# A change to a kernel

A Trainium2 kernel in raw Bass. Each change is traced through the code before it is run; then its result is given, and at the end why.

## The inputs

From the reference program:

~~~python
D_MODEL = 1024
BATCH = 1
SEQ = 256
DEPTH = 1
HEAD_DIM = 64
FOX_HEADS = D_MODEL // 2 // HEAD_DIM
RWKV_HEADS = D_MODEL // 2 // HEAD_DIM
FOX_WIDTH = FOX_HEADS * HEAD_DIM
RWKV_WIDTH = RWKV_HEADS * HEAD_DIM
D_MIX = FOX_WIDTH + RWKV_WIDTH
Q_BLOCK = 128
RMS_EPS = 1e-6
LNX_EPS = 64e-5
DECAY_LORA = max(32, int(round(1.8 * D_MODEL ** 0.5 / 32)) * 32)
ICLR_LORA = max(32, int(round(1.8 * D_MODEL ** 0.5 / 32)) * 32)
GATE_LORA = max(32, int(round(0.6 * D_MODEL ** 0.8 / 32)) * 32)
FOX_SPLITS = [FOX_WIDTH, FOX_WIDTH, FOX_WIDTH, FOX_WIDTH, FOX_HEADS, FOX_HEADS, FOX_HEADS]
RWKV_SPLITS = [RWKV_WIDTH, RWKV_WIDTH, RWKV_WIDTH, DECAY_LORA, ICLR_LORA, GATE_LORA]
FOX_COLS = sum(FOX_SPLITS)
RWKV_COLS = sum(RWKV_SPLITS)
D_IN_PROJ = FOX_COLS + RWKV_COLS
FORGET_BIAS_MEAN = 3.0
N_EXPERTS = 64
N_GROUPS = 8
TOPK_GROUPS = 4
TOP_K = 6
D_EXPERT = 256
D_SHARED = 256
ROUTED_SCALE = 2.5
EXPERT_BLOCK = 256
GROUP_HEADS = 4
N_GROUPS_2 = 4
N_IN = sum(IN_SIZES)
def setup_inputs(seed=0):
    out = dict(first_inputs(seed))
    for name, value in second_inputs(seed + 1).items():
        if name != "x":
            out[name + "_2"] = value
    return out
def setup_inputs(seed=0):
    import zlib
    import numpy as np
    out = dict(_drawn_inputs(seed))
    spreads = {}
    factors = {'fox_qn_g': 3.002,
     'fox_kn_g': 3.23,
     'rw_decay_up': 12.095,
     'mlstm_norm_2': 3.22,
     'hgrn_norm_2': 3.206,
     'ffn_conv_b_2': 8.0,
     'fox_on_g': 3.223,
     'rw_lnx_g': 3.026,
     'rw_lnx_b': 5.112}
    for name, (base, spread) in spreads.items():
        noise = np.random.default_rng([zlib.crc32(name.encode()), seed]).standard_normal(out[name].shape)
        drawn = base * np.exp(spread * noise) if base else spread * noise
        out[name] = jnp.asarray(drawn.astype(out[name].dtype))
    for name, factor in factors.items():
        out[name] = (out[name] * factor).astype(out[name].dtype)
    return out
~~~

## The kernel

This version passes the check below. Parts that the changes do not touch are left out, as marked.

~~~python
import math
from contextlib import ExitStack
import concourse.bass as bass
# ... lines 4 to 9 stand in the diff
P = 128
T = 2
D = 1024
KT = D // P
BANK = 512
# ... lines 15 to 18 left out
DECAY_R, ICLR_R, GATE_R = 64, 64, 160
RW_COLS = 3 * W1 + DECAY_R + ICLR_R + GATE_R
EXPERTS, GROUPS, TOP_GROUPS, TOP_K = 64, 8, 4, 6
# ... lines 22 to 27 stand in the diff
(M_Q, M_K, M_V, M_O) = (i * GW for i in range(4))
M_I, M_F = 4 * GW, 4 * GW + GH
(C_B, C_C, C_H, A_Q, A_K, A_V, H_Q, H_F, H_I, H_G) = (4 * GW + 2 * GH + i * GW for i in range(10))
# ... lines 31 to 41 left out
def shape_constants():
    row = np.arange(P)[:, None]
# ... lines 44 to 51 left out
    strict, incl = f(row < col), f(row <= col)
    c["wkv_mask"] = f(np.concatenate([strict, incl, strict, incl], 1))
    lv = []
    for level in range(LEVELS):
        n = 1 << level
        lv.append(((row // (2 * n)) == (col // (2 * n))) & ((row // n) % 2 == 1) & ((col // n) % 2 == 0))
    c["level"] = f(np.concatenate(lv, 1))
# ... lines 59 to 64 stand in the diff
    c["tril_strict"] = f(row > col)
    lt, span = [], []
    for level in range(LEVELS):
        n = 1 << level
        lt.append(lv[level].T)
        same = (row // (2 * n)) == (col // (2 * n))
        up_r, up_c = (row // n) % 2 == 1, (col // n) % 2 == 1
# ... lines 72 to 97 left out
def build(nc, A, consts, out):
    def load_cols(name, lo, n):
        return A[name].rearrange("(k p) n -> p k n", p=P)[:, :, lo:lo + n]
    def bcast(ap1d):
        return bass.AP(ap1d.tensor, ap1d.offset, [[0, P], [1, ap1d.shape[-1]]])
# ... lines 103 to 108 stand in the diff
        RING = 2
        ring = sb("ring", [P, RING, KT * BANK + BANK])
        x = sb("x", [P, T, D])
        xn = sb("xn", [P, T, D])
        xT = sb("xT", [P, KT, T * P])
        mod = sb("mod", [P, 3, D])
        gain = sb("gain", [P, 2, D])
        small = sb("small", [P, 64])
        ones = sb("ones", [1, P])
        cst = {}
        for name in CONST_0:
            cst[name] = sb("c_" + name, list(consts[name].shape))
        tmp = sb("tmp", [P, D])
        silu_c = sb("silu_c", [P, KT, P])
        ones_pp = sb("ones_pp", [P, P])
        SH, SC, GT = range(3)
# ... lines 125 to 129 left out
        gate_up = sb("gate_up", [P, 2, BANK], rw_stack)
# ... lines 131 to 181 left out
        rel = sb("rel", [BUCKETS + 1, GH], p2_stack)
        for name in CONST_2:
            cst[name] = sb("c_" + name, list(consts[name].shape), p2_stack)
# ... lines 185 to 203 stand in the diff
        ms = sb("ms", [P, 28, T * GH], mix_stack)
        e_row = sb("e_row", [GH, 2, T * P], mix_stack)
        qT2 = sb("qT2", [P, 2, T * P], mix_stack)
# ... lines 207 to 239 left out
        bank = [ctx.enter_context(nc.psum_tensor(f"bank{i}", [P, BANK], F32)) for i in range(8)]
        w_full = [sem(f"w_full{i}") for i in range(RING)]
        w_used = sem("w_used")
# ... lines 243 to 246 left out
        sc_mm = sem("sc_mm")
        sc_evac = sem("sc_evac")
# ... lines 249 to 287 left out
        u_evac = sem("u_evac")
        state_ready = sem("state_ready")
        y_ready = sem("y_ready")
# ... lines 291 to 304 stand in the diff
        rel_made = sem("rel_made")
        rel_mm = sem("rel_mm")
        rel_copied = sem("rel_copied")
# ... lines 308 to 339 left out
        def job(kind, w, lo, n, kt=KT, bias=None):
            dst = lambda slot: ring[:, slot, 0:kt * n].rearrange("p (k n) -> p k n", k=kt)
# ... lines 342 to 348 left out
        for which, h in ADA_FIRST:
# ... lines 350 to 352 left out
        for lo, n in FOX_JOBS + RW_JOBS:
            job("in", "w_in", lo, n)
        for which, h in ADA_GATE:
            job("ada", "ada_w", which * D + h * BANK, BANK, bias="ada_b")
        for which, h in ADA_FIRST:
# ... lines 358 to 362 left out
        for lo in range(0, IN2, BANK):
# ... lines 364 to 369 left out
        for i in range(FF_JOBS):
            job("ffn", "w_ffn_in_2", i * 256, 256)
            dst = lambda slot, lo=0: ring[:, slot, 0:KT * BANK].rearrange("p (k n) -> p k n", k=KT)[:, :, lo:lo + 256]
# ... lines 373 to 390 left out
        J_IN2 = J_GATE2 + 2
# ... lines 392 to 398 left out
        def after(j, t=0):
# ... lines 400 to 407 left out
        SC_FOX = 1
        SC_LORA = SC_FOX + HEADS
# ... lines 410 to 416 stand in the diff
        SC_X = SC_HG + 3 * (LEVELS + 1)
        TP_H2 = TP_Y + 4
# ... lines 419 to 429 left out
        def slot(h):
# ... lines 431 to 434 left out
        block = ctx.enter_context(nc.Block())
        @block.sync
        def _(sp):
            def stream(first, last):
                for j in range(first, last):
                    if j >= RING:
                        sp.wait_ge(w_used, j - RING + 1)
# ... lines 442 to 460 stand in the diff
            sp.wait_ge(store_done, 16)
        @block.scalar
        def _(act):
            chain = [0]
            def link(ins):
                chain[0] += 1
                ins.then_inc(act_chain, 1)
                act.wait_ge(act_chain, chain[0])
            rstd_n = [0]
            def rstd(dst, src):
                rstd_n[0] += 1
                act.wait_ge(inv_var, rstd_n[0])
                act.activation(dst, src, ACT.Sqrt).then_inc(rstd_done, 1)
            def lin_copy(j, t, dst):
                act.wait_ge(lin_mm, after(j, t))
                act.activation(dst, bank[outputs[(j, t)] % 2][:, 0:jobs[j][2]], ACT.Copy).then_inc(lin_evac, 1)
# ... lines 477 to 481 left out
            act.dma_start(small[:, 0:KT], A["c"]).then_inc(c_loaded, 16)
            act.dma_start(x[:, :, :], A["x"].rearrange("(t p) d -> p t d", p=P)).then_inc(x_loaded, 16)
            act.dma_start(gain[:, 0, :], bcast(A["norm1_g"])).then_inc(gain_loaded[0], 16)
            act.dma_start(gain[:, 1, :], bcast(A["norm2_g"])).then_inc(gain_loaded[1], 16)
            for name in CONST_0 + CONST_1:
                act.dma_start(cst[name][:, :], consts[name]).then_inc(const_loaded, 16)
            for i, name in enumerate(("fox_qn_g", "fox_kn_g", "fox_on_g")):
                act.dma_start(fxp[:, i, :], bcast(A[name])).then_inc(par_loaded, 16)
            act.dma_start(forget_b[:, :], bcast(A["fox_forget_b"])).then_inc(par_loaded, 16)
            act.dma_start(mu[:, :], bcast(A["rw_mu"])).then_inc(par_loaded, 16)
            for i, name in enumerate(("rw_w0", "rw_a0", "rw_k_k", "rw_k_a", "rw_r_k", "rw_lnx_g", "rw_lnx_b")):
                act.dma_start(rwp[:, i, :], bcast(A[name])).then_inc(par_loaded, 16)
            act.dma_start(lora_up[0:DECAY_R, :], A["rw_decay_up"]).then_inc(par_loaded, 16)
            act.dma_start(lora_up[DECAY_R:P, :], A["rw_iclr_up"]).then_inc(par_loaded, 16)
            act.dma_start(gate_up[:, 0, :], A["rw_gate_up"][0:P, :]).then_inc(par_loaded, 16)
            act.dma_start(gate_up[0:GATE_R - P, 1, :], A["rw_gate_up"][P:GATE_R, :]).then_inc(par_loaded, 16)
            act.wait_ge(c_loaded, 16)
            act.activation(small[:, KT:2 * KT], small[:, 0:KT], ACT.Silu).then_inc(silu_done, 1)
# ... lines 500 to 544 left out
            for t in range(T):
                act.wait_ge(sc_mm, SC_CUM + t + 1)
# ... lines 547 to 552 left out
            act.wait_ge(sc_mm, SC_CUM + 3)
            act.activation(ws[:, 2, 0:4], bank[6 + (SC_CUM + 2) % 2][:, 0:4], ACT.Exp).then_inc(rw_exp, 1)
            for t in range(T):
                act.wait_ge(u_mm, 3 * t + 1)
                act.activation(rhs_u[:, 0, :], bank[2][:, :], ACT.Copy).then_inc(u_evac, 1)
                act.wait_ge(u_mm, 3 * t + 2)
                act.activation(rhs_u[:, 1, :], bank[3][:, :], ACT.Copy).then_inc(u_evac, 1)
                act.wait_ge(u_mm, 3 * t + 3)
                act.activation(y_rw[:, t, :], bank[2][:, :], ACT.Copy).then_inc(u_evac, 1)
            rstd(ws[:, 1, :], ws[:, 0, :])
# ... lines 563 to 568 stand in the diff
            for i, name in enumerate(ROWS):
                act.dma_start(rows2[:, i, :], bcast(A[name])).then_inc(p2_loaded, 16)
            for i in range(3):
                act.dma_start(rows2[:, 3 + i, :], bcast(A["sconv_w_2"][i])).then_inc(p2_loaded, 16)
            act.dma_start(conv_w[:, :, :], A["ffn_conv_w_2"]).then_inc(p2_loaded, 16)
            act.dma_start(conv_b[:, :], A["ffn_conv_b_2"]).then_inc(p2_loaded, 16)
            act.wait_ge(rel_made, 1)
            act.dma_start(rel[0:BUCKETS, :], A["rel_bias_2"]).then_inc(p2_loaded, 16)
            for name in CONST_2:
                act.dma_start(cst[name][:, :], consts[name]).then_inc(p2_loaded, 16)
            rstd(small[:, 18:20], small[:, 16:18])
            act.wait_ge(x1_ready, 2)
            for h in range(2):
                lin_copy(J_GATE2 + h, 0, mod[:, GT, h * BANK:(h + 1) * BANK])
            act.wait_ge(xn_ready, 2)
            for i in range(2):
                act.dma_start(gain_of(i), bcast(A[GAINS[i]])).then_inc(p2_loaded, 16)
# ... lines 586 to 607 stand in the diff
                act.dma_start(hankel[:, h, :], bass.AP(row.tensor, row.offset, [list(row.ap[0]), [1, P], [1, 2 * P]]))\
                    .then_inc(rel_copied, 16)
            rstd(small[:, 18:20], small[:, 16:18])
            rstd(small[:, 18:20], small[:, 16:18])
            for j in range(N_IN2):
                lo, n = jobs[J_IN2 + j][1:3]
                for t in range(T):
                    lin_copy(J_IN2 + j, t, z2[:, t, lo:lo + n])
                if j == 2:
                    act.wait_ge(lin_evac, after(J_IN2 + j, 1))
# ... lines 618 to 621 left out
            act.wait_ge(lin_evac, after(J_IN2 + N_IN2 - 1, 1))
# ... lines 623 to 625 left out
            act.activation(z2[:, :, H_G:H_G + GW], z2[:, :, H_G:H_G + GW], ACT.Silu).then_inc(hg_act, 1)
# ... lines 627 to 651 left out
            for level in range(LEVELS + 1):
                n = SC_HG + 3 * level
                act.wait_ge(sc_mm, n + 1)
# ... lines 655 to 659 left out
            act.dma_start(mem[:, :, :], A["mem_2"].rearrange("(t p) d -> p t d", p=P)).then_inc(mem_loaded, 16)
# ... lines 661 to 682 left out
            for i in range(4):
                act.wait_ge(lin_mm, after(J_CO, i))
                act.activation(hbuf[:, i // 2, (i % 2) * BANK:(i % 2 + 1) * BANK],
                               bank[outputs[(J_CO, i)] % 2][:, :], ACT.Copy).then_inc(lin_evac, 1)
# ... lines 687 to 689 left out
            def ffn_silu(i):
# ... lines 691 to 693 left out
                act.activation(siluT[:, i % 2, :, :], convT[:, i % 2, :, :], ACT.Silu).then_inc(silu_ready, 1)
# ... lines 695 to 711 left out
        def _(pe):
            full = [0] * RING
# ... lines 714 to 742 left out
            def score_bank():
                n = sc_n[0]
                sc_n[0] += 1
                if n >= 2:
                    pe.wait_ge(sc_evac, n - 1)
                return bank[6 + n % 2]
# ... lines 749 to 762 left out
            xTk = lambda k, t: xT[:, k, t * P:(t + 1) * P]
# ... lines 764 to 823 left out
            mm.then_inc(sc_mm, 1)
            for t in range(T):
# ... lines 826 to 829 left out
                for h in range(HEADS):
# ... lines 831 to 836 left out
                    pe.matmul(b[:, 3 * P:4 * P], tt(KTT_), tt(RT_), start=True, stop=True).then_inc(sc_mm, 1)
                for g in range(2):
# ... lines 839 to 843 left out
                    mm.then_inc(sc_mm, 1)
# ... lines 845 to 879 left out
                for h in range(HEADS):
                    c = slice(h * HD, (h + 1) * HD)
                    mm = pe.matmul(bank[2][:, c], gram[:, slot(h), 2, :], V(h), start=(t == 0), stop=True,
                                   skip_group_check=True)
# ... lines 884 to 891 left out
                for h in range(HEADS):
                    c = slice(h * HD, (h + 1) * HD)
                    pe.matmul(bank[2][:, c], gram[:, slot(h), 1, :], rhs_u[:, 1, c], start=(t == 0), stop=False,
                              skip_group_check=True)
                    mm = pe.matmul(bank[2][:, c], gram[:, slot(h), 3, :], V(h), start=False, stop=True,
                                   skip_group_check=True)
                mm.then_inc(u_mm, 1)
                if t == 0:
                    b = score_bank()
                    for pair in range(4):
                        c = slice(pair * P, (pair + 1) * P)
# ... lines 903 to 905 left out
                    mm.then_inc(sc_mm, 1)
            pe.wait_ge(y_ready, 1)
            transpose_all(xn)
# ... lines 909 to 921 stand in the diff
                    mm = pe.matmul(b[:, t * EXPERTS:(t + 1) * EXPERTS], xTk(k, t), router_w[:, k, :],
                                   start=(k == 0), stop=(k == KT - 1))
# ... lines 924 to 973 stand in the diff
            pe.matmul(bank[2][0:GH, 0:3 * P], rel[:, :], cst["bucket"][:, :], start=True, stop=True).then_inc(rel_mm, 1)
            pe.wait_ge(xn_ready, 3)
            transpose_all(xn)
            pe.wait_ge(tp_evac, TP_IN2 + 4)
            for j in range(N_IN2):
                dense(J_IN2 + j, xTk, bias=True)
# ... lines 980 to 983 left out
            pe.matmul(b[:, GH:2 * GH], ones_pp[:, :], ms[:, 3, 0:GH], start=False, stop=True).then_inc(sc_mm, 1)
# ... lines 985 to 1002 left out
            def weights(h):
                pe.matmul(score_bank()[:, 0:2 * P], cst["neg_head"][:, h * P:(h + 1) * P], e_row[0:GH, 1, :],
                          start=True, stop=True).then_inc(sc_mm, 1)
                b = score_bank()
                pe.matmul(b[:, 0:2 * P], head_of(kT2, h, 0, P), head_of(qT2, h), start=True, stop=True)
                pe.matmul(b[:, 2 * P:3 * P], head_of(kT2, h, P, 2 * P), head_of(qT2, h, P, 2 * P),
                          start=True, stop=True).then_inc(sc_mm, 1)
# ... lines 1010 to 1027 left out
            def moba_scores(h):
# ... lines 1029 to 1032 left out
                pe.matmul(b[:, P:3 * P], cst["anti"][:, :], hankel[:, h, :], start=False, stop=True).then_inc(sc_mm, 1)
# ... lines 1034 to 1196 left out
            def link(ins):
                n[0] += 1
                ins.then_inc(pool_chain, 1)
                pool.wait_ge(pool_chain, n[0])
# ... lines 1201 to 1220 left out
        def _(dve):
            chain = [0]
            def link(ins):
                chain[0] += 1
                ins.then_inc(vec_chain, 1)
                dve.wait_ge(vec_chain, chain[0])
# ... lines 1227 to 1419 left out
            dve.sem_inc(sc_evac, 1)
# ... lines 1421 to 1423 left out
            for t in range(T):
# ... lines 1425 to 1427 left out
                for h in range(HEADS):
                    n = base + h
                    dve.wait_ge(sc_mm, n + 1)
                    dve.tensor_tensor(gram[:, slot(h), :, :], four(bank[6 + n % 2]),
                                      cst["wkv_mask"][:, :].rearrange("p (i c) -> p i c", i=4), ALU.mult)\
                        .then_inc(sc_evac, 1)
                for level in range(LEVELS):
                    for g in range(2):
                        hs = slice(4 * g, 4 * g + 4)
                        if level == 0:
                            n = base + HEADS + g
                            dve.wait_ge(sc_mm, n + 1)
                            link(dve.tensor_tensor(amat[:, hs, :], four(bank[6 + n % 2]), level_mask(0), ALU.mult))
                            dve.sem_inc(sc_evac, 1)
# ... lines 1442 to 1456 left out
                if t == 0:
                    n = base + HEADS + 2
                    dve.wait_ge(sc_mm, n + 1)
# ... lines 1460 to 1462 left out
                    dve.sem_inc(sc_evac, 1)
# ... lines 1464 to 1486 left out
            for j in range(2):
                for t in range(T):
# ... lines 1489 to 1491 left out
                    dve.tensor_tensor(tmp[:, 0:BANK], bank[o % 2][:, :], mod[:, GT, c], ALU.mult).then_inc(lin_evac, 1)
# ... lines 1493 to 1499 left out
            rsqrt_mean(small[:, 16:18], small[:, 16:18], D, RMS_EPS)
            dve.wait_ge(gain_loaded[1], 16)
            link(dve.scalar_tensor_tensor(mod[:, SC, :], mod[:, SC, :], 1.0, gain[:, 1, :], ALU.add, ALU.mult))
            for t in range(T):
                link(dve.scalar_tensor_tensor(xn[:, t, :], x[:, t, :], small[:, 18 + t:19 + t], mod[:, SC, :],
                                              ALU.mult, ALU.mult))
# ... lines 1506 to 1512 stand in the diff
            def top(values, n, k, mask):
                for t in range(T):
# ... lines 1515 to 1535 left out
            for t in range(T):
# ... lines 1537 to 1540 left out
                link(dve.tensor_tensor(by_group(masked[:, t, :]), by_group(sel[:, t, :]), wide(gmask), ALU.mult))
                link(dve.tensor_tensor(by_group(masked[:, t, :]), by_group(masked[:, t, :]),
                                       wide(group[:, t, 0:GROUPS]), ALU.add))
            top(masked, EXPERTS, TOP_K, picked)
            for t in range(T):
                link(dve.tensor_tensor(wts[:, t, :], score[:, t, :], picked[:, t, :], ALU.mult))
# ... lines 1547 to 1565 stand in the diff
                link(dve.tensor_tensor(x[:, t, :], x[:, t, :], tmp[:, :], ALU.add))
            dve.sem_inc(x2_ready, 1)
            FINAL, MIX_PRE, MIX_POST, MEM, CROSS_PRE, CROSS_POST, FFN_PRE, FFN_POST = range(8)
            def norm_into(dst, src, g):
# ... lines 1570 to 1593 left out
            dve.wait_ge(lin_evac, after(J_IN2 + C_H // BANK + (C_H % BANK + GW > BANK), 1))
            link(dve.tensor_tensor(conv[:, 0, :, :], z2[:, :, C_C:C_C + GW], z2[:, :, C_H:C_H + GW], ALU.mult))
            dve.sem_inc(conv_prod, 1)
            dve.wait_ge(sc_mm, SC_G2 + 1)
            link(dve.tensor_copy(ms[:, 4, :], bank[6 + SC_G2 % 2][:, 0:T * GH]))
            dve.sem_inc(sc_evac, 1)
# ... lines 1600 to 1606 left out
            def pair_copy(dst):
                dve.tensor_copy(dst[:, :, :], next_tp()[:, :].rearrange("p (i c) -> p i c", i=2)).then_inc(tp_evac, 1)
# ... lines 1609 to 1637 left out
            for h in range(GH):
                n = SC_ML + 2 * h
                dve.wait_ge(sc_mm, n + 1)
# ... lines 1641 to 1645 left out
                dve.sem_inc(sc_evac, 1)
                dve.sem_inc(d_ready, 1)
                dve.wait_ge(sc_mm, n + 2)
# ... lines 1649 to 1722 left out
            for level in range(LEVELS + 1):
# ... lines 1724 to 1742 left out
                for parity in range(2):
# ... lines 1744 to 1746 left out
                    if level < LEVELS:
                        mask = cst["level_t"][:, level * P:(level + 1) * P].unsqueeze(1).broadcast_to([P, 4, P])
                        dst = a if level == 0 else tmp[:, 0:BANK].rearrange("p (i c) -> p i c", i=4)
# ... lines 1750 to 1840 left out
def kernel(**inputs):
# ... lines 1842 to 1844 left out
    arrays, A = {}, {}
    for name in INPUTS:
# ... lines 1847 to 1859 left out
        A[name] = nc.dram_tensor("in_" + name, a.shape, mybir.dt.from_np(a.dtype), kind="ExternalInput").ap()
    consts = {}
    for name, a in shape_constants().items():
        arrays["const_" + name] = a
        consts[name] = nc.dram_tensor("const_" + name, a.shape, F32, kind="ExternalInput").ap()
# ... lines 1865 to 1868 left out
~~~

## The check

Each version is built for the chip and then run in the instruction-level simulator with its race detector on. The run must end, and the outputs must be finite and agree with the reference within bounds. A version can fail by a data race, a semaphore race, a deadlock, NaN or inf, wrong values, a read of memory that it has not written, or a refusal by the build. The simulator fills memory that was never written with NaN and refuses most reads of bytes that still belong to an earlier tile.

## Change 1, to the kernel above

~~~diff
--- before.py
+++ after.py
@@ -4,6 +4,7 @@
 import numpy as np
 from concourse import mybir
 F32 = mybir.dt.float32
+I32 = mybir.dt.int32
 ALU = mybir.AluOpType
 ACT = mybir.ActivationFunctionType
 AX = mybir.AxisListType
@@ -22,6 +23,12 @@
 GROUP_SIZE = EXPERTS // GROUPS
 D_E = 256
 ROUTED_SCALE = 2.5
+CS = 64
+TH = [CS * i for i in range(T * P // CS)]
+MAX_CHUNKS = (T * P * TOP_K + EXPERTS * (CS - 1)) // CS
+MAX_QUADS = -(-MAX_CHUNKS // 4)
+NC = 4 * MAX_QUADS + 4
+UNMATCHED = 4096.0
 GH = 4
 GW = GH * HD
 IN2 = 14 * GW + 2 * GH
@@ -59,6 +66,8 @@
     half = f((row >= P // 2) & (np.arange(2)[None, :] == 0)) + f((row < P // 2) & (np.arange(2)[None, :] == 1))
     c["halves"] = half
     c["pairs"] = f((row // HD) == (col // HD))
+    idx = np.concatenate([np.arange(NC), TH, np.arange(1, CS + 1)])[None, :] + np.zeros((P, 1))
+    c["moe_idx"] = f(np.concatenate([idx, row], 1))
     c["anti"] = f(row + col == P - 1)
     causal_t = np.where(row <= col, 0.0, MASKED)
     c["causal_t"] = f(np.concatenate([causal_t, np.zeros((P, P)), causal_t], 1))
@@ -103,6 +112,8 @@
     ctx = ExitStack()
     def sb(name, shape, stack=ctx):
         return stack.enter_context(nc.sbuf_tensor(name, shape, F32))
+    def stack_i32(stack, name, shape):
+        return stack.enter_context(nc.sbuf_tensor(name, shape, I32))
     def sem(name):
         return ctx.enter_context(nc.semaphore(name))
     with ctx:
@@ -185,19 +196,45 @@
         rel_row = sb("rel_row", [GH, 3 * P], p2_stack)
         hankel = sb("hankel", [P, GH, 2 * P], p2_stack)
         moe_stack = ExitStack()
-        SLOTS = 2
         GU_W = KT * 2 * D_E
         DN_W = (D_E // P) * D
-        ew = sb("ew", [P, SLOTS, GU_W + DN_W], moe_stack)
-        router_w = sb("router_w", [P, KT, EXPERTS], moe_stack)
-        router_b = sb("router_b", [P, EXPERTS], moe_stack)
-        score = sb("score", [P, T, EXPERTS], moe_stack)
-        sel = sb("sel", [P, T, EXPERTS], moe_stack)
-        rt = sb("rt", [P, 6, T, EXPERTS], moe_stack)
-        wts = sb("wts", [P, T, EXPERTS], moe_stack)
-        silu_g = sb("silu_g", [P, T, D_E], moe_stack)
-        act_e = sb("act_e", [P, T, D_E], moe_stack)
-        act_eT = sb("act_eT", [P, T, D_E // P, P], moe_stack)
+        gu_odd = sb("gu_odd", [P, 2, GU_W], moe_stack)
+        dn = sb("dn", [P, 4, DN_W], moe_stack)
+        moe_idx = sb("moe_idx", list(consts["moe_idx"].shape), moe_stack)
+        chunk_no, thresholds = moe_idx[:, 0:NC], moe_idx[0:EXPERTS, NC:NC + len(TH)]
+        slot_no = moe_idx[:, NC + len(TH):NC + len(TH) + CS]
+        expert_no = moe_idx[0:EXPERTS, NC + len(TH) + CS:NC + len(TH) + CS + 1]
+        taken = [0]
+        def in_gu_odd(rows, *dims):
+            n = math.prod(dims)
+            a = gu_odd[0:rows, 1, taken[0]:taken[0] + n]
+            taken[0] += n
+            assert taken[0] <= GU_W
+            return a if len(dims) == 1 else a.rearrange(("p (a b) -> p a b", "p (a b c) -> p a b c")[len(dims) - 2],
+                                                        **dict(zip("ab", dims[:-1])))
+        router_w = in_gu_odd(P, KT, EXPERTS)
+        router_b = in_gu_odd(P, EXPERTS)
+        score = in_gu_odd(P, T, EXPERTS)
+        sel = in_gu_odd(P, T, EXPERTS)
+        rt = in_gu_odd(P, 6, T, EXPERTS)
+        wts = in_gu_odd(P, T, EXPERTS)
+        maskT = in_gu_odd(EXPERTS, T * P)
+        rankT = in_gu_odd(EXPERTS, T * P)
+        wtsT = in_gu_odd(EXPERTS, T * P)
+        of_chunk = in_gu_odd(EXPERTS, 2, NC)
+        rc = sb("rc", [P, 16], moe_stack)
+        place = sb("place", [P, T, NC], moe_stack)
+        weight = sb("weight", [P, T, NC], moe_stack)
+        expert_of = stack_i32(moe_stack, "expert_of", [1, NC])
+        quads_i = stack_i32(moe_stack, "quads_i", [1, 1])
+        hgT = xT[:, :, 0:P]
+        y_sb = mod[:, SC, :]
+        pick = mod[:, SH, 0:BANK].rearrange("p (b t c) -> p b t c", b=2, t=T)
+        putT = mod[:, SH, BANK:D].rearrange("p (b t c) -> p b t c", b=2, t=T)
+        silu_g = silu_c[:, 4:8, :].rearrange("p (t b) c -> p t (b c)", t=T)
+        act_e = tmp[:, 0:BANK].rearrange("p (t c) -> p t c", t=T)
+        act_eT = tmp[:, BANK:D].rearrange("p (t k c) -> p t k c", t=T, k=D_E // P)
+        put = silu_c[:, 0:4, :].rearrange("p (b t) c -> p b t c", b=2)
         moe_stack.close()
         mix_stack = ExitStack()
         z2 = sb("z2", [P, T, IN2], mix_stack)
@@ -291,14 +328,27 @@
         x1_ready = sem("x1_ready")
         router_loaded = sem("router_loaded")
         router_sig = sem("router_sig")
-        e_full = [sem(f"e_full{i}") for i in range(SLOTS)]
-        e_used = sem("e_used")
+        sh_full = sem("sh_full")
+        gu_full = [sem(f"gu_full{i}") for i in range(2)]
+        dn_full = [sem(f"dn_full{i}") for i in range(2)]
+        mixer_read = sem("mixer_read")
+        routed = sem("routed")
+        quads_ready = sem("quads_ready")
+        pick_ready = sem("pick_ready")
+        gather_mm = sem("gather_mm")
+        gather_copied = sem("gather_copied")
         gu_mm = sem("gu_mm")
         gate_act = sem("gate_act")
         act_made = sem("act_made")
         actT_mm = sem("actT_mm")
         actT_copied = sem("actT_copied")
         down_mm = sem("down_mm")
+        y_copied = sem("y_copied")
+        put_mm = sem("put_mm")
+        put_copied = sem("put_copied")
+        spread_mm = sem("spread_mm")
+        experts_added = sem("experts_added")
+        experts_copied = sem("experts_copied")
         x2_ready = sem("x2_ready")
         w_done = sem("w_done")
         p2_loaded = sem("p2_loaded")
@@ -410,7 +460,8 @@
         SC_CUM = SC_LORA + 6
         SC_GRAM = SC_CUM + 3
         SC_ROUTER = SC_GRAM + 21
-        SC_G2 = SC_ROUTER + 1
+        SC_ROUTE = SC_ROUTER + 1
+        SC_G2 = SC_ROUTE + 4
         SC_ML = SC_G2 + 1
         SC_MOBA = SC_ML + 2 * GH
         SC_HG = SC_MOBA + GH
@@ -442,19 +493,32 @@
                     for dst, src in jobs[j][4]:
                         sp.dma_start(dst(j % RING), src).then_inc(w_full[j % RING], 16)
             stream(0, J_IN2)
-            def expert(slot, gate_w, up_w, down_w):
-                dst = ew[:, slot, 0:GU_W].rearrange("p (k n) -> p k n", k=KT)
-                sp.dma_start(dst[:, :, 0:D_E], gate_w.rearrange("(k p) n -> p k n", p=P)).then_inc(e_full[slot], 16)
-                sp.dma_start(dst[:, :, D_E:2 * D_E], up_w.rearrange("(k p) n -> p k n", p=P)).then_inc(e_full[slot], 16)
-                sp.dma_start(ew[:, slot, GU_W:].rearrange("p (k n) -> p k n", k=D_E // P),
-                             down_w.rearrange("(k p) n -> p k n", p=P)).then_inc(e_full[slot], 16)
-            sp.wait_ge(e_used, 1)
-            expert(0, A["sh_w_gate"], A["sh_w_up"], A["sh_w_down"])
-            with sp.Fori(0, EXPERTS // SLOTS) as i:
-                for k in range(SLOTS):
-                    e = i * SLOTS + k
-                    sp.wait_ge(e_used, e + 1)
-                    expert((k + 1) % SLOTS, A["exp_w_gate"][e], A["exp_w_up"][e], A["exp_w_down"][e])
+            def gate_up(dst, gate_w, up_w, full):
+                dst = dst.rearrange("p (k n) -> p k n", k=KT)
+                sp.dma_start(dst[:, :, 0:D_E], gate_w.rearrange("(k p) n -> p k n", p=P)).then_inc(full, 16)
+                sp.dma_start(dst[:, :, D_E:2 * D_E], up_w.rearrange("(k p) n -> p k n", p=P)).then_inc(full, 16)
+            def down(dst, down_w, full):
+                sp.dma_start(dst.rearrange("p (k n) -> p k n", k=D_E // P),
+                             down_w.rearrange("(k p) n -> p k n", p=P)).then_inc(full, 16)
+            sp.wait_ge(mixer_read, 1)
+            gate_up(gu_odd[:, 0, :], A["sh_w_gate"], A["sh_w_up"], sh_full)
+            down(dn[:, 2, :], A["sh_w_down"], sh_full)
+            sp.wait_ge(quads_ready, 1)
+            sp.wait_ge(w_used, J_IN2)
+            quads = sp.value_load(quads_i[0:1, 0:1], min_val=1, max_val=MAX_QUADS)
+            with sp.Fori(0, quads) as i:
+                for parity in range(2):
+                    p = i * 2 + parity
+                    e = [sp.value_load(expert_of[0:1, bass.ds(i * 4 + 2 * parity + c, 1)], min_val=0,
+                                       max_val=EXPERTS - 1) for c in range(2)]
+                    sp.wait_ge(gu_mm, p + 1)
+                    for c in range(2):
+                        gate_up(ring[:, c, 0:GU_W] if parity == 0 else gu_odd[:, c, :],
+                                A["exp_w_gate"][e[c]], A["exp_w_up"][e[c]], gu_full[parity])
+                    sp.wait_ge(spread_mm, p + 2)
+                    for c in range(2):
+                        down(dn[:, 2 * parity + c, :], A["exp_w_down"][e[c]], dn_full[parity])
+            sp.wait_ge(experts_copied, 1)
             stream(J_IN2, len(jobs))
             sp.wait_ge(out_ready, 1)
             sp.dma_start(out.rearrange("(t p) d -> p t d", p=P), x[:, :, :]).then_inc(store_done, 16)
@@ -563,6 +627,7 @@
             act.wait_ge(y_ready, 1)
             act.dma_start(router_w[:, :, :], A["router_w"].rearrange("(k p) n -> p k n", p=P)).then_inc(router_loaded, 16)
             act.dma_start(router_b[:, :], bcast(A["router_bias"])).then_inc(router_loaded, 16)
+            act.dma_start(moe_idx[:, :], consts["moe_idx"]).then_inc(router_loaded, 16)
             for i, name in enumerate(GAINS):
                 if i >= 2:
                     act.dma_start(gain_of(i), bcast(A[name])).then_inc(p2_loaded, 16)
@@ -586,22 +651,43 @@
             act.wait_ge(sc_mm, SC_ROUTER + 1)
             act.activation(score[:, :, :], bank[6 + SC_ROUTER % 2][:, 0:T * EXPERTS].rearrange("p (t e) -> p t e", t=T),
                            ACT.Sigmoid).then_inc(router_sig, 1)
-            def expert_gate(u, t):
-                act.wait_ge(gu_mm, u * T + t + 1)
+            for t in range(T):
+                act.wait_ge(gu_mm, t + 1)
                 act.activation(silu_g[:, t, :], bank[4 + t][:, 0:D_E], ACT.Silu).then_inc(gate_act, 1)
-            def expert_actT(u, t):
-                act.wait_ge(actT_mm, u * T + t + 1)
+            for t in range(T):
+                act.wait_ge(actT_mm, t + 1)
                 act.activation(act_eT[:, t, :, :], bank[6 + t][:, 0:D_E].rearrange("p (k c) -> p k c", c=P),
                                ACT.Copy).then_inc(actT_copied, 1)
-            expert_gate(0, 0)
-            expert_gate(0, 1)
-            expert_actT(0, 0)
-            with act.Fori(0, EXPERTS) as e:
-                expert_actT(e, 1)
-                expert_gate(e + 1, 0)
-                expert_gate(e + 1, 1)
-                expert_actT(e + 1, 0)
-            expert_actT(EXPERTS, 1)
+            def gathered(p):
+                act.wait_ge(gu_mm, p + 2)
+                for h in range(2):
+                    act.wait_ge(gather_mm, p * 2 + h + 1)
+                    act.activation(hgT[:, 4 * h:4 * h + 4, :], bank[6 + h][:, :].rearrange("p (k c) -> p k c", c=P),
+                                   ACT.Copy).then_inc(gather_copied, 1)
+            def put_copy(p, parity):
+                act.wait_ge(put_mm, p + 1)
+                act.activation(putT[:, parity, :, :], bank[5][:, 2 * P:4 * P].rearrange("p (t c) -> p t c", t=T),
+                               ACT.Copy).then_inc(put_copied, 1)
+            gathered(0)
+            put_copy(0, 0)
+            act.wait_ge(quads_ready, 1)
+            quads = act.value_load(quads_i[0:1, 0:1], min_val=1, max_val=MAX_QUADS)
+            with act.Fori(0, quads) as i:
+                for parity in range(2):
+                    p = i * 2 + parity
+                    act.wait_ge(gu_mm, p + 3)
+                    act.activation(silu_g[:, 0, :], bank[4][:, 0:D_E], ACT.Silu).then_inc(gate_act, 1)
+                    gathered(p + 1)
+                    act.wait_ge(actT_mm, p + 3)
+                    act.activation(act_eT[:, 0, :, :], bank[5][:, 0:D_E].rearrange("p (k c) -> p k c", c=P),
+                                   ACT.Copy).then_inc(actT_copied, 1)
+                    act.wait_ge(spread_mm, p + 3)
+                    for h in range(2):
+                        act.wait_ge(down_mm, p * 2 + 1 + h)
+                        act.activation(y_sb[:, h * BANK:(h + 1) * BANK], bank[6 + h][:, :], ACT.Copy)\
+                            .then_inc(y_copied, 1)
+                    put_copy(p + 1, 1 - parity)
+            act.sem_inc(experts_copied, 1)
             act.wait_ge(hankel_made, 1)
             for h in range(GH):
                 row = rel_row[h:h + 1, :]
@@ -909,13 +995,13 @@
             pe.wait_ge(tp_evac, TP_Y + 4)
             for j in range(2):
                 dense(J_OUT + j, xTk)
-            pe.sem_inc(e_used, 1)
+            pe.sem_inc(mixer_read, 1)
             for j in range(2):
                 dense(J_GATE2 + j, cb, 1, True)
             pe.wait_ge(xn_ready, 2)
             transpose_all(xn)
             pe.wait_ge(tp_evac, TP_H2 + 4)
-            pe.wait_ge(router_loaded, 32)
+            pe.wait_ge(router_loaded, 48)
             b = score_bank()
             for t in range(T):
                 for k in range(KT):
@@ -924,50 +1010,114 @@
             mm.then_inc(sc_mm, 1)
             pe.wait_ge(lin_evac, after(J_GATE2 + 1))
             pe.wait_ge(sc_evac, SC_ROUTER + 1)
-            def gate_up_half(u, t, slot, half):
-                for k in range(half * KT // 2, (half + 1) * KT // 2):
-                    mm = pe.matmul(bank[4 + t][:, :], xTk(k, t), ew[:, slot, k * BANK:(k + 1) * BANK],
+            pe.wait_ge(sh_full, 48)
+            for t in range(T):
+                for k in range(KT):
+                    mm = pe.matmul(bank[4 + t][:, :], xTk(k, t), gu_odd[:, 0, k * BANK:(k + 1) * BANK],
                                    start=(k == 0), stop=(k == KT - 1))
-                if half:
-                    mm.then_inc(gu_mm, 1)
-            def act_transpose(u, t):
-                pe.wait_ge(act_made, u * T + t + 1)
+                mm.then_inc(gu_mm, 1)
+            mask = rt[:, 2, :, :]
+            pe.wait_ge(routed, 1)
+            b = score_bank()
+            for t in range(T):
+                pe.matmul(b[0:EXPERTS, t * P:(t + 1) * P], mask[:, t, :], cst["ident"][:, :], start=True, stop=True)
+            pe.matmul(b[0:EXPERTS, 2 * P:3 * P], mask[:, 0, :], cst["triu"][:, :], start=True, stop=True)
+            pe.matmul(b[0:EXPERTS, 3 * P:4 * P], mask[:, 1, :], cst["triu"][:, :], start=True, stop=False)
+            pe.matmul(b[0:EXPERTS, 3 * P:4 * P], mask[:, 0, :], ones_pp[:, :], start=False, stop=True).then_inc(sc_mm, 1)
+            b = score_bank()
+            for t in range(T):
+                mm = pe.transpose(b[0:EXPERTS, t * P:(t + 1) * P], wts[:, t, :], cst["ident"][:, :])
+            mm.then_inc(sc_mm, 1)
+            pe.wait_ge(routed, 2)
+            b = score_bank()
+            pe.matmul(b[0:EXPERTS, 0:1], cst["triu"][0:EXPERTS, 0:EXPERTS], rc[0:EXPERTS, 0:1], start=True, stop=True)
+            pe.matmul(b[:, 1:2], ones_pp[0:EXPERTS, :], rc[0:EXPERTS, 0:1], start=True, stop=True).then_inc(sc_mm, 1)
+            pe.wait_ge(routed, 3)
+            b = score_bank()
+            for t in range(T):
+                tok = slice(t * P, (t + 1) * P)
+                c = slice(t * NC, (t + 1) * NC)
+                pe.matmul(b[:, c], rankT[:, tok], of_chunk[:, 0, :], start=True, stop=False)
+                pe.matmul(b[:, c], ones_pp[0:EXPERTS, :], of_chunk[:, 1, :], start=False, stop=True)
+                c = slice((2 + t) * NC, (3 + t) * NC)
+                pe.matmul(b[:, c], wtsT[:, tok], of_chunk[:, 0, :], start=True, stop=True)
+            pe.matmul(b[0:1, 4 * NC:5 * NC], expert_no, of_chunk[:, 0, :], start=True, stop=True).then_inc(sc_mm, 1)
+            pe.wait_ge(sc_evac, SC_ROUTE + 4)
+            for t in range(T):
+                pe.wait_ge(act_made, t + 1)
                 for i in range(D_E // P):
                     mm = pe.transpose(bank[6 + t][:, i * P:(i + 1) * P], act_e[:, t, i * P:(i + 1) * P],
                                       cst["ident"][:, :])
                 mm.then_inc(actT_mm, 1)
-            def down(u, t, slot, first=False, last=False):
-                pe.wait_ge(actT_copied, u * T + t + 1)
+            for t in range(T):
+                pe.wait_ge(actT_copied, t + 1)
                 for h in range(2):
                     for k in range(D_E // P):
-                        lo = GU_W + k * D + h * BANK
-                        mm = pe.matmul(bank[2 * t + h][:, :], act_eT[:, t, k, :], ew[:, slot, lo:lo + BANK],
-                                       start=(first and k == 0), stop=(last and k == D_E // P - 1),
+                        lo = k * D + h * BANK
+                        mm = pe.matmul(bank[2 * t + h][:, :], act_eT[:, t, k, :], dn[:, 2, lo:lo + BANK],
+                                       start=(k == 0), stop=False, skip_group_check=True)
+                mm.then_inc(spread_mm, 1)
+            CHUNKS = (slice(0, CS), slice(CS, 2 * CS))
+            def gather(p, parity):
+                pe.wait_ge(pick_ready, p * 8 + 8)
+                pe.wait_ge(y_copied, p * 2 + 2)
+                for k in range(KT):
+                    for t in range(T):
+                        mm = pe.matmul(bank[6 + k // 4][:, k % 4 * P:(k % 4 + 1) * P], xn[:, t, k * P:(k + 1) * P],
+                                       pick[:, parity, t, :], start=(t == 0), stop=(t == T - 1))
+                    if k % 4 == 3:
+                        mm.then_inc(gather_mm, 1)
+            def put_transpose(p, parity):
+                pe.wait_ge(actT_copied, p + 2)
+                for t in range(T):
+                    mm = pe.transpose(bank[5][:, (2 + t) * P:(3 + t) * P], put[:, parity, t, :], cst["ident"][:, :])
+                mm.then_inc(put_mm, 1)
+            def spread(p, parity, last=False):
+                pe.wait_ge(y_copied, p * 2 + 4)
+                pe.wait_ge(put_copied, p + 1)
+                for t in range(T):
+                    for h in range(2):
+                        mm = pe.matmul(bank[2 * t + h][:, :], putT[:, 1 - parity, t, :],
+                                       y_sb[:, h * BANK:(h + 1) * BANK], start=False, stop=last,
                                        skip_group_check=True)
-                mm.then_inc(down_mm, 1)
-                if t == T - 1:
-                    pe.wait_ge(down_mm, u * T + t + 1)
-                    pe.sem_inc(e_used, 1)
-            def expert_unit(u, slot, full, first=False, previous_first=False):
-                pe.wait_ge(e_full[slot], full)
-                gate_up_half(u, 0, slot, 0)
-                if not first:
-                    act_transpose(u - 1, 1)
-                gate_up_half(u, 0, slot, 1)
-                if not first:
-                    down(u - 1, 1, (slot + 1) % SLOTS, first=previous_first)
-                gate_up_half(u, 1, slot, 0)
-                act_transpose(u, 0)
-                gate_up_half(u, 1, slot, 1)
-                down(u, 0, slot, first=first)
-            expert_unit(0, 0, 48, first=True)
-            expert_unit(1, 1, 48, previous_first=True)
-            expert_unit(2, 0, 96)
-            with pe.Fori(1, EXPERTS // SLOTS) as i:
-                expert_unit(i * SLOTS + 1, 1, i * 48 + 48)
-                expert_unit(i * SLOTS + 2, 0, i * 48 + 96)
-            act_transpose(EXPERTS, 1)
-            down(EXPERTS, 1, 0, last=True)
+                return mm
+            gather(0, 0)
+            put_transpose(0, 0)
+            quads = pe.value_load(quads_i[0:1, 0:1], min_val=1, max_val=MAX_QUADS)
+            with pe.Fori(0, quads) as i:
+                for parity in range(2):
+                    p = i * 2 + parity
+                    gu_w = (lambda c: ring[:, c, 0:GU_W]) if parity == 0 else (lambda c: gu_odd[:, c, :])
+                    pe.wait_ge(gather_copied, p * 2 + 2)
+                    pe.wait_ge(act_made, p + 2)
+                    pe.wait_ge(gu_full[parity], i * 64 + 64)
+                    for k in range(KT):
+                        for c in range(2):
+                            mm = pe.matmul(bank[4][CHUNKS[c], :], hgT[:, k, CHUNKS[c]],
+                                           gu_w(c)[:, k * BANK:(k + 1) * BANK], start=(k == 0), stop=(k == KT - 1))
+                    mm.then_inc(gu_mm, 1)
+                    gather(p + 1, 1 - parity)
+                    pe.wait_ge(put_copied, p + 1)
+                    pe.wait_ge(act_made, p + 3)
+                    for k in range(D_E // P):
+                        mm = pe.transpose(bank[5][:, k * P:(k + 1) * P], act_e[:, 0, k * P:(k + 1) * P],
+                                          cst["ident"][:, :])
+                    mm.then_inc(actT_mm, 1)
+                    spread(p, parity).then_inc(spread_mm, 1)
+                    pe.wait_ge(dn_full[parity], i * 32 + 32)
+                    pe.wait_ge(actT_copied, p + 3)
+                    for h in range(2):
+                        pe.wait_ge(gather_copied, p * 2 + 3 + h)
+                        for k in range(D_E // P):
+                            for c in range(2):
+                                lo = k * D + h * BANK
+                                mm = pe.matmul(bank[6 + h][CHUNKS[c], :], act_eT[:, 0, k, CHUNKS[c]],
+                                               dn[:, 2 * parity + c, lo:lo + BANK], start=(k == 0),
+                                               stop=(k == D_E // P - 1))
+                        mm.then_inc(down_mm, 1)
+                    put_transpose(p + 1, 1 - parity)
+            spread(quads * 2, 0, last=True).then_inc(experts_added, 1)
+            pe.wait_ge(experts_copied, 1)
             pe.wait_ge(p2_loaded, 16 * N_P2)
             pe.wait_ge(router_sig, 1)
             pe.wait_ge(x2_ready, 1)
@@ -1506,7 +1656,7 @@
                 link(dve.tensor_tensor(xn[:, t, :], xn[:, t, :], mod[:, SH, :], ALU.add))
             dve.sem_inc(xn_ready, 1)
             untranspose()
-            dve.wait_ge(router_loaded, 32)
+            dve.wait_ge(router_loaded, 48)
             dve.wait_ge(router_sig, 1)
             dve.sem_inc(sc_evac, 1)
             best8, group, picked, eq, cum, masked = (rt[:, i, :, :] for i in range(6))
@@ -1547,19 +1697,74 @@
                 link(dve.tensor_reduce(best8[:, t, 9:10], wts[:, t, :], AX.X, ALU.add))
                 link(dve.reciprocal(best8[:, t, 9:10], best8[:, t, 9:10]))
                 link(dve.tensor_scalar(wts[:, t, :], wts[:, t, :], best8[:, t, 9:10], ROUTED_SCALE, ALU.mult, ALU.mult))
-            def expert_act(u, t, weight, first=False):
-                dve.wait_ge(gate_act, u * T + t + 1)
-                if not first:
-                    dve.wait_ge(actT_mm, (u - 1) * T + t + 1)
-                dve.scalar_tensor_tensor(act_e[:, t, :], silu_g[:, t, :], weight, bank[4 + t][:, D_E:2 * D_E],
-                                         ALU.mult, ALU.mult).then_inc(act_made, 1)
-            for t in range(T):
-                expert_act(0, t, 1.0, first=True)
-            with dve.Fori(0, EXPERTS) as e:
-                for t in range(T):
-                    expert_act(e + 1, t, wts[:, t, bass.ds(e, 1)])
-            for t in range(T):
-                dve.wait_ge(down_mm, EXPERTS * T + t + 1)
+            dve.sem_inc(routed, 1)
+            for t in range(T):
+                dve.wait_ge(gate_act, t + 1)
+                dve.tensor_tensor(act_e[:, t, :], silu_g[:, t, :], bank[4 + t][:, D_E:2 * D_E], ALU.mult)\
+                    .then_inc(act_made, 1)
+            n = SC_ROUTE
+            dve.wait_ge(sc_mm, n + 1)
+            ranks = bank[6 + n % 2]
+            link(dve.tensor_copy(maskT[:, :], ranks[0:EXPERTS, 0:T * P]))
+            link(dve.tensor_scalar(rc[0:EXPERTS, 4:4 + len(TH)], thresholds, ranks[0:EXPERTS, 4 * P - 1:4 * P], None,
+                                   ALU.is_lt))
+            link(dve.tensor_reduce(rc[0:EXPERTS, 0:1], rc[0:EXPERTS, 4:4 + len(TH)], AX.X, ALU.add))
+            dve.sem_inc(routed, 1)
+            link(dve.scalar_tensor_tensor(rankT[:, :], ranks[0:EXPERTS, T * P:2 * T * P], UNMATCHED, maskT[:, :],
+                                          ALU.add, ALU.mult))
+            link(dve.tensor_scalar(rankT[:, :], rankT[:, :], -UNMATCHED, None, ALU.add))
+            dve.sem_inc(sc_evac, 1)
+            dve.wait_ge(sc_mm, n + 2)
+            link(dve.tensor_copy(wtsT[:, :], bank[6 + (n + 1) % 2][0:EXPERTS, 0:T * P]))
+            dve.sem_inc(sc_evac, 1)
+            dve.wait_ge(sc_mm, n + 3)
+            link(dve.tensor_copy(rc[0:EXPERTS, 2:3], bank[6 + (n + 2) % 2][0:EXPERTS, 0:1]))
+            link(dve.tensor_copy(rc[:, 3:4], bank[6 + (n + 2) % 2][:, 1:2]))
+            dve.sem_inc(sc_evac, 1)
+            link(dve.tensor_tensor(rc[0:EXPERTS, 1:2], rc[0:EXPERTS, 2:3], rc[0:EXPERTS, 0:1], ALU.subtract))
+            mine, minus = of_chunk[:, 0, :], of_chunk[:, 1, :]
+            link(dve.tensor_scalar(mine, chunk_no[0:EXPERTS, :], rc[0:EXPERTS, 1:2], None, ALU.is_ge))
+            link(dve.scalar_tensor_tensor(mine, chunk_no[0:EXPERTS, :], rc[0:EXPERTS, 2:3], mine, ALU.is_lt, ALU.mult))
+            link(dve.scalar_tensor_tensor(minus, chunk_no[0:EXPERTS, :], rc[0:EXPERTS, 1:2], mine, ALU.subtract,
+                                          ALU.mult))
+            link(dve.tensor_scalar(minus, minus, -float(CS), None, ALU.mult))
+            dve.sem_inc(routed, 1)
+            first_of_quad = chunk_no[:, 0:NC].rearrange("p (q c) -> p q c", c=4)[:, :, 0]
+            link(dve.tensor_scalar(mod[:, SC, 0:NC // 4], first_of_quad, rc[:, 3:4], None, ALU.is_lt))
+            link(dve.tensor_reduce(rc[:, 8:9], mod[:, SC, 0:NC // 4], AX.X, ALU.add))
+            link(dve.tensor_copy(quads_i[:, :], rc[0:1, 8:9]))
+            dve.wait_ge(sc_mm, n + 4)
+            tables = bank[6 + (n + 3) % 2]
+            link(dve.tensor_copy(expert_of[:, :], tables[0:1, 4 * NC:5 * NC]))
+            link(dve.tensor_copy(place[:, :, :], tables[:, 0:2 * NC].rearrange("p (t c) -> p t c", t=T)))
+            link(dve.tensor_copy(weight[:, :, :], tables[:, 2 * NC:4 * NC].rearrange("p (t c) -> p t c", t=T)))
+            dve.sem_inc(sc_evac, 1)
+            dve.sem_inc(quads_ready, 1)
+            def make_pick(p, parity):
+                for t in range(T):
+                    for c in range(2):
+                        at_chunk = bass.ds(p * 2 + c, 1)
+                        dve.tensor_scalar(pick[:, parity, t, c * CS:(c + 1) * CS], slot_no, place[:, t, at_chunk],
+                                          None, ALU.is_equal).then_inc(pick_ready, 1)
+                        dve.tensor_scalar(put[:, parity, t, c * CS:(c + 1) * CS], slot_no, place[:, t, at_chunk],
+                                          weight[:, t, at_chunk], ALU.is_equal, ALU.mult).then_inc(pick_ready, 1)
+            link(dve.memset(y_sb, 0.0))
+            link(dve.memset(putT[:, 1, :, :], 0.0))
+            dve.sem_inc(y_copied, 4)
+            make_pick(0, 0)
+            make_pick(1, 1)
+            quads = dve.value_load(quads_i[0:1, 0:1], min_val=1, max_val=MAX_QUADS)
+            with dve.Fori(0, quads) as i:
+                for parity in range(2):
+                    p = i * 2 + parity
+                    dve.wait_ge(gate_act, p + 3)
+                    dve.wait_ge(actT_mm, p + 2)
+                    dve.tensor_tensor(act_e[:, 0, :], silu_g[:, 0, :], bank[4][:, D_E:2 * D_E], ALU.mult)\
+                        .then_inc(act_made, 1)
+                    dve.wait_ge(put_mm, p + 1)
+                    make_pick(p + 2, parity)
+            dve.wait_ge(experts_added, 1)
+            for t in range(T):
                 for h in range(2):
                     c = slice(h * BANK, (h + 1) * BANK)
                     link(dve.tensor_tensor(tmp[:, c], bank[2 * t + h][:, :], mod[:, GT, c], ALU.mult))
~~~

### Trace

1. The hunks, in order.
- Header: `I32`, CS=64, TH=[0,64,128,192]. MAX_CHUNKS=(1536+4032)//64=87, MAX_QUADS=22, NC=92.
- Constants: `moe_idx`, width 92+4+64+1=161.
- Buffers: `ew` becomes `gu_odd` and `dn`. Routing tables go into `gu_odd[:,1]`. `rc`, `place`, `weight` and two int32 tiles are new. Aliases land in `xT`, `mod`, `silu_c`, `tmp`.
- Semaphores: `e_full` and `e_used` go, about fifteen arrive. SC_G2 moves up by four.
- SP: dynamic loop over quads, two chunks per half trip.
- ACT, PE, DVE: shared expert, routing, then gather/expert/spread loops. Banks 0-3 accumulate, 4 holds gate/up, 5 transposes, 6/7 gather and down.

2. Shapes and space. `in_gu_odd` takes 512+64+128+128+768+128+3*256+184=2680 words, below GU_W=4096. The MoE stack goes from 15552 to about 17022 words per partition, and the lines for the total are left out. `ring[:, c, 0:GU_W]` needs 4096 of 4608 words. The tables bank needs 5*92=460 of 512 columns.

3. Are all new operands written before use? `moe_idx` is loaded by the third router DMA; PE and DVE both wait `router_loaded` 48. `mask = rt[:,2]` is `picked`, linked before `routed` 1. `rc[0:64,0:1]` precedes `routed` 2, and `of_chunk` precedes `routed` 3. The memsets write `y_sb` and `putT[:,1]` before `sem_inc(y_copied, 4)`. The PSUM operand of `tensor_scalar` is a pointer scalar on DVE, and each instruction has at most one PSUM tensor input.

4. Is the routing arithmetic right? Inclusive ranks give column 511 as each expert's count. Counting thresholds below it gives ceil(count/64): 0→0, 64→1, 65→2, 256→4. `rc[2]` is the inclusive chunk sum and `rc[1]` the start. `place` is rank-64*(chunk-start), compared with slots 1..64. An unselected token gives about -4096 and an unused chunk gives 0, so neither matches. This needs `triu` to be inclusive. Its definition is left out, though the ranks and chunk sums use it consistently. The total is at most 87, so quads is 1 to 22.

5. Score banks. SC_ROUTE+0..3 are four `score_bank()` calls, and DVE gives four `sc_evac` increments. SC_G2 moves by four, so later bank parity holds. The call for SC_ROUTE+2 waits `sc_evac` SC_ROUTE+1, given after `rankT`. `routed` 2 comes earlier, so no cycle forms. Shared transposes into 6/7 wait SC_ROUTE+4.

6. Can SP overwrite live weights? At p=0, ring is free by `w_used` J_IN2. At p=1, `gu_mm` 2 means the shared gate/up has read `gu_odd[:,0]`. The tables in `gu_odd[:,1]` had their last reads before `quads_ready`, whose DVE predecessor waited `sc_mm` n+4. At p=2 the wait is `gu_mm` 3, which is the p=0 product. At p=45 it is 46=2+44, the p=43 product. For `dn`, p=1 waits `spread_mm` 3: the shared part gave 2 and spread(0) the third, issued after the shared read of `dn[2]`. p=2 waits 4, spread(1), issued after down(0). The Trainium skill, on TensorE, says matmuls complete in program order, so these counts cover the reads.

7. Can DMA completions mix? `gu_full[parity]` gains four times 16 per trip and PE waits `i*64+64`. The next fill of that parity is issued only after the product that passed this wait. `dn_full` gains 32 and the same holds through `spread_mm`. The Trainium skill on DMA warns that two transfers in flight can fill one count early. Here each wait asks for the sum of everything issued, so partial arrivals cannot meet it.

8. PE trip p=0. gu(0) wants `gather_copied` 2, `act_made` 2, `gu_full[0]` 64. gather(1) wants `pick_ready` 16, met by the two initial picks, and `y_copied` 4, met by the memset. Transposes want `put_copied` 1 and `act_made` 3. spread(0) uses zero `y_sb` and zero `putT[:,1]`. Down wants `gather_copied` 3 and 4. put_transpose(1) wants `actT_copied` 3. ACT gives silu after `gu_mm` 3, gathered(1), `actT_copied` 3, then y after `spread_mm` 3, then put_copy(1). DVE gives `act_made` 3 after `gate_act` 3 and `actT_mm` 2, then waits `put_mm` 1 and makes pick 2. No cycle appears.

9. Middle trip p=5. gather(6) waits `y_copied` 14=4+10, the copies of down(4), so 6/7 are empty. gathered(6) waits `gu_mm` 8, so `hgT` was read by gu(5). spread(5) reads `putT[:,0]` for pair 4. put_copy(6,0) overwrites it after `spread_mm` 8=2+6, which is spread(5). make_pick(7,1) waits `put_mm` 6, after which gather(5) and put_transpose(5) have read.

10. Last trip and exit. p=2q-1 makes gather(2q), put_copy(2q) and pick 2q+1, reaching chunk 4q+3, at most 91, inside NC. spread(2q) waits `y_copied` 4q+4 and `put_copied` 2q+1, and uses `putT[:,1]`, the last pair's. `act.sem_inc(experts_copied)` is a sequencer increment; does it promise too much? PE already waited on every ACT result. SP needs only the ring reads finished, and ACT's wait on the final `put_mm` gives that.

11. PSUM collisions. Bank 4: ACT's read ends at `gate_act` before DVE reads, and PE rewrites after `act_made` p+2. Bank 5: put_copy ends before the activation transposes (`put_copied` p+1), and put_transpose(p+1) waits `actT_copied` p+3. Banks 6/7: down waits each gather half, and ACT reads each half after its `down_mm`.

12. Accumulation bits. Interleaved `CHUNKS` groups write partitions 0-63 and 64-127. The Trainium skill, on PSUM, makes zero regions per bank and quadrant, so one chunk's start leaves the other alone. Gather closes each column group before the next start. In banks 0-3 only the shared k=0 has start, and no later start touches them.

13. Aliases. `silu_c` has its last visible reader in J_GATE2, and PE issues that before `gu_mm` 1. `mod` SH/SC reads are linked before `xn_ready`. `act_eT` is rewritten after `actT_mm` p+3, which follows down(p-1). `tmp` at the tail waits `experts_added`. `quads_i` is read by PE after `pick_ready` 8, hence after its write.

14. Weighing. No printed line gives a fault. The riskiest new access is SP's fill of `gu_odd[:,1]` over the routing tables, closed by `sp.wait_ge(quads_ready, 1)` after DVE's `sc_mm` n+4 wait. What remains is space, the builder's dynamic loop bound, and hidden lines. The forecast is a pass.

Verdict before the run: it passes the check (chance of passing: 82 in 100).

### Result

The version passed the check.

## Why change 1 passed

A near version failed with a data race:

~~~text
RaceCondition: Single-core race (core 0)
WRITE(dn) without proper synchronization with prior op READ(dn) which is PE instruction #1056, but this WRITE is only synchronized with PE instructions through #1055. The current op is SDMA packets on HWDGE queue of SP (qSPDynamicHW) engines 0,1,2,3,4,5,6,7,8,9,10,11,12,13,14,15 (#54 on engine 0).
Prior Instruction I-2275 :  PE Matmult wait:S[gather_copied]>=R[PE_tmp_2253] out=[dt.float32@bank7_set:[[512, 64], [1, 512]]] in=[dt.float32@dn_set+512:[[8192, 128], [1, 512]], dt.float32@tmp_set+512:[[1024, 128], [1, 64]]] start_tensor_calc=True stop_tensor_calc=False tile_size=(128, 64) tile_position=(0, 0) 
[cut]
~~~

From that version to this one (the hunks that bear on the fault; 2 others are left out):

~~~diff
--- before.py
+++ after.py
@@ -516,5 +516,5 @@
                         gate_up(ring[:, c, 0:GU_W] if parity == 0 else gu_odd[:, c, :],
                                 A["exp_w_gate"][e[c]], A["exp_w_up"][e[c]], gu_full[parity])
-                    sp.wait_ge(down_mm, p + 1)
+                    sp.wait_ge(spread_mm, p + 2)
                     for c in range(2):
                         down(dn[:, 2 * parity + c, :], A["exp_w_down"][e[c]], dn_full[parity])
@@ -1057,8 +1057,8 @@
                         mm = pe.matmul(bank[2 * t + h][:, :], act_eT[:, t, k, :], dn[:, 2, lo:lo + BANK],
                                        start=(k == 0), stop=False, skip_group_check=True)
-                mm.then_inc(down_mm, 1)
+                mm.then_inc(spread_mm, 1)
             CHUNKS = (slice(0, CS), slice(CS, 2 * CS))
             def gather(p, parity):
-                pe.wait_ge(pick_ready, p + 1)
+                pe.wait_ge(pick_ready, p * 8 + 8)
                 pe.wait_ge(y_copied, p * 2 + 2)
                 for k in range(KT):
~~~

The easiest place to break is reuse of `dn`. At p=2 SP refills `dn[:, 0]` and `dn[:, 1]`, which down(0) reads in both halves. `sp.wait_ge(spread_mm, p + 2)` then asks for 4: the shared expert gives 2, spread(0) the third, spread(1) the fourth. spread(1) is issued after both halves of down(0), and the Trainium skill on TensorE says matmuls start and complete in program order.

The near version waited `down_mm, p + 1`. The shared expert gave 2 there and each half of down(p) one more, so p=2 asked for 3, which is only the h=0 half of down(0). The message fits. The read it names writes bank7 from `dn` at offset 512 and `tmp` at offset 512, with 64 output partitions: h=1, k=0, c=0 of slot 0. It is #1056, and the write is ordered only through #1055, the last matmul of h=0. That the write is the p=2 refill is likely, since the message names no trip. The rule comes from the code's counts: with two increments per pair, a threshold rising by one falls behind. Moving SP's wait to `spread_mm`, and the shared increments with it, makes it one increment per pair, and the threshold then covers down(p-2), the last read of that slot.

On a chip. No chip run of this version is shown, and a pass in the simulator leaves that open.

The trace in hindsight. Step 6 decided it: "p=2 waits 4, spread(1), issued after down(0)" is exactly the order that the near version lacked. Its other example is sound as arithmetic but false as a trip: "At p=45 it is 46=2+44, the p=43 product" names a trip that never runs. MAX_QUADS is 22, so the last p is 43; SP waits there for `gu_mm` 44=2+42, the p=41 product. The conclusion stands. The space, SP/PE/ACT/DVE loop and bank counts of the other steps recount correctly. Step 4 rested on the left-out definition of `triu`, and step 2 on an unprinted space total. The pass settles both, along with the loop bound read by `value_load`, for the simulated build and input.

To carry over. When a buffer refill waits on a counter, count the increments per trip and the start-up ones, then check that the threshold names an instruction at or after the last read of that slot, not the first half of a two-part read.
